# A change to a kernel

A Trainium2 kernel in Tile for eight cores. Each change is traced through the code before it is run; then its result is given, and at the end why.

## The inputs

From the reference program:

~~~python
D_MODEL = 1024
BATCH = 1
SEQ = 128
DEPTH = 2
DEC_BATCH = 1
DEC_SEQ = 1024
PAST_LEN = 128
GRID_W = 64
N_MIXERS = 2
EXPAND = 2
D_INNER = EXPAND * D_MODEL
N_HEADS = 8
HEAD_DIM = D_INNER // (2 * N_HEADS)
V_DIM = 2 * HEAD_DIM
AXIS_DIM = HEAD_DIM // 2
ROPE_BASE = 10000.0
N_FOURIER_GROUPS = 8
FOURIER_GROUP_DIM = D_INNER // N_FOURIER_GROUPS
N_FOURIER_LAYERS = (DEPTH + 1) // 2
N_ATTN_LAYERS = DEPTH // 2
Q_BLOCK = 128
EPS = 1e-6
LAMBDA_STD = 0.1
kernel_name = 'hybrid_fnet_diffattn_dit_step'
_drawn_inputs = setup_float32
def setup_float32(seed: int = 0) -> dict:
    key = jax.random.key(0)
    ks = jax.random.split(key, 19)
    nrm = jax.random.normal
    f32 = jnp.float32
    return {
        'x_prompt': nrm(ks[0], (BATCH, SEQ, D_MODEL), f32),
        'x_sample': nrm(ks[1], (DEC_BATCH, DEC_SEQ, D_MODEL), f32),
        'cache_k': nrm(ks[2], (DEC_BATCH, N_ATTN_LAYERS, PAST_LEN, N_HEADS, 2 * HEAD_DIM), f32),
        'cache_v': nrm(ks[3], (DEC_BATCH, N_ATTN_LAYERS, PAST_LEN, N_HEADS, V_DIM), f32),
        'c': nrm(ks[4], (DEC_BATCH, D_MODEL), f32),
        'c_ctx': nrm(ks[5], (D_MODEL,), f32),
        'norm_g': 1.0 + 0.01 * nrm(ks[6], (DEPTH, D_MODEL), f32),
        'w_ada': 0.5 * D_MODEL ** -0.5 * nrm(ks[7], (DEPTH, D_MODEL, 3 * D_MODEL), f32),
        'b_ada': 0.01 * nrm(ks[8], (DEPTH, 3 * D_MODEL), f32),
        'w_in_fourier': D_MODEL ** -0.5 * nrm(ks[9], (N_FOURIER_LAYERS, D_MODEL, 2 * D_INNER), f32),
        'w_out_fourier': D_INNER ** -0.5 * nrm(ks[10], (N_FOURIER_LAYERS, D_INNER, D_MODEL), f32),
        'w_in_attn': D_MODEL ** -0.5 * nrm(ks[11], (N_ATTN_LAYERS, D_MODEL, 4 * D_INNER), f32),
        'w_out_attn': D_INNER ** -0.5 * nrm(ks[12], (N_ATTN_LAYERS, D_INNER, D_MODEL), f32),
        'lam_q1': LAMBDA_STD * nrm(ks[13], (N_ATTN_LAYERS, HEAD_DIM), f32),
        'lam_k1': LAMBDA_STD * nrm(ks[14], (N_ATTN_LAYERS, HEAD_DIM), f32),
        'lam_q2': LAMBDA_STD * nrm(ks[15], (N_ATTN_LAYERS, HEAD_DIM), f32),
        'lam_k2': LAMBDA_STD * nrm(ks[16], (N_ATTN_LAYERS, HEAD_DIM), f32),
        'subln_g': 1.0 + 0.01 * nrm(ks[17], (N_ATTN_LAYERS, V_DIM), f32),
        'final_norm_g': 1.0 + 0.01 * nrm(ks[18], (D_MODEL,), f32),
    }
def setup_float32(seed=0):
    import zlib
    import numpy as np
    out = dict(_drawn_inputs(seed))
    spreads = {}
    factors = {'cache_k': 7.531,
     'cache_v': 6.55,
     'norm_g': 5.907,
     'b_ada': 4.032,
     'lam_q1': 64.0,
     'lam_k1': 64.0,
     'lam_q2': 7.231,
     'lam_k2': 7.907,
     'subln_g': 63.831,
     'final_norm_g': 32.638}
    for name, (base, spread) in spreads.items():
        noise = np.random.default_rng([zlib.crc32(name.encode()), seed]).standard_normal(out[name].shape)
        drawn = base * np.exp(spread * noise) if base else spread * noise
        out[name] = __import__('jax').numpy.asarray(drawn.astype(out[name].dtype))
    for name, factor in factors.items():
        out[name] = (out[name] * factor).astype(out[name].dtype)
    return out
def setup_inputs():
    return {k: jnp.asarray(v).astype(jnp.bfloat16) for k, v in setup_float32(0).items()}
~~~

## The kernel

This version passes the check below.

~~~python
import math
import numpy as np
import concourse.bass as bass
from concourse import mybir
G = [list(range(8))]
BF = mybir.dt.bfloat16
F16 = mybir.dt.float16
F32 = mybir.dt.float32
AF = mybir.ActivationFunctionType
OP = mybir.AluOpType
AX = mybir.AxisListType
EPS = 1e-6
LAM_INIT = 0.8 - 0.6 * math.exp(-0.3)
def input_shard_spec():
    eight = ("core_a", "core_b", "hbm")
    return {
        "w_ada": (None, None, eight),
        "cache_k": (None, None, None, eight, None),
        "cache_v": (None, None, None, eight, None),
    }
def _tables():
    c = np.arange(256)
    def cs(f, a, b, n):
        return f(2 * np.pi * ((a[:, None] * b[None, :]) % n) / n)
    kc = np.arange(129)
    cc = cs(np.cos, c, kc, 256)
    ss = cs(np.sin, c, kc, 256)
    tp = np.concatenate([cc, ss], 1) / 1024.0
    tm = np.concatenate([cc, -ss], 1) / 1024.0
    t = np.stack([tp, tm], 0).reshape(2, 2, 128, 258).transpose(2, 0, 1, 3)
    m = np.arange(512)
    n = np.arange(512)
    cn = cs(np.cos, m, n, 1024).reshape(4, 128, 512).transpose(1, 0, 2)
    sn = cs(np.sin, m, n, 1024).reshape(4, 128, 512).transpose(1, 0, 2)
    seq = np.stack([cn, sn], 1)
    mp = np.arange(128)
    sc = math.sqrt(1024.0 / 128.0)
    seqp = np.stack([cs(np.cos, mp, mp, 128) * sc, cs(np.sin, mp, mp, 128) * sc], 1)
    alt = ((-1.0) ** np.arange(514))[None, :]
    rows = np.repeat(np.arange(16), 64)
    cols = np.tile(np.arange(64), 16)
    inv = 10000.0 ** (-np.arange(0, 64, 2) / 64.0)
    ar, ac = rows[:, None] * inv, cols[:, None] * inv
    ang = np.concatenate([ar, ar, ac, ac], -1).T
    rope = np.stack([np.cos(ang), np.sin(ang)], 1)
    rot = np.zeros((128, 128))
    for a in (0, 64):
        for j in range(32):
            rot[a + 32 + j, a + j] = -1.0
            rot[a + j, a + 32 + j] = 1.0
    eye = np.eye(128)
    f16 = lambda x: np.ascontiguousarray(x).astype(np.float16)
    return dict(
        t=f16(t.reshape(128, -1)),
        seq=f16(seq.reshape(128, -1)),
        seqp=f16(seqp.reshape(128, -1)),
        alt=f16(alt),
        altc=f16(np.repeat(((-1.0) ** np.arange(128))[:, None], 2, 1)),
        rope=f16(rope.reshape(128, -1)),
        re=f16(np.concatenate([rot, eye], 1)),
    )
def kernel(tc, ins, outs):
    nc = tc.nc
    V, S, PE, PL, SP = nc.vector, nc.scalar, nc.tensor, nc.gpsimd, nc.sync
    T = {k: nc.inline_tensor(v, name="tab_" + k) for k, v in _tables().items()}
    from contextlib import ExitStack
    with ExitStack() as es:
        pool = es.enter_context(tc.sbuf_pool(name="main", bufs=1))
        p0g = tc.sbuf_pool(name="p0", bufs=1)
        p0 = p0g.__enter__()
        cst = p0.tile([128, 2, 8], BF, name="cst")
        wada = [p0.tile([128, 8, 384], BF, name=f"wada{l}") for l in range(2)]
        xs_ = ins["x_sample"][0].rearrange("(n t) c -> t n c", t=128)
        xt = p0.tile([128, 9, 1024], BF, name="xt")
        re = pool.tile([128, 256], F16, name="re")
        rows = p0.tile([74, 128], BF, name="rows")
        SP.dma_start(out=cst[:, 0, :], in_=ins["c_ctx"].rearrange("(p k) -> p k", k=8))
        S.dma_start(out=wada[0][:], in_=ins["w_ada"][0].rearrange("(p k) c -> p k c", k=8))
        SP.dma_start(out=cst[:, 1, :], in_=ins["c"][0].rearrange("(p k) -> p k", k=8))
        SP.dma_start(out=xt[:, 0:2, :], in_=xs_[:, 0:2, :])
        S.dma_start(out=re[:], in_=T["re"][:, :])
        S.dma_start(out=xt[:, 2:4, :], in_=xs_[:, 2:4, :])
        SP.dma_start(out=rows[0:16, :], in_=ins["norm_g"].rearrange("l (k p) -> (l k) p", p=128))
        SP.dma_start(out=rows[16:64, :], in_=ins["b_ada"].rearrange("l (k p) -> (l k) p", p=128))
        SP.dma_start(out=rows[64:72, :], in_=ins["final_norm_g"].rearrange("(k p) -> k p", p=128))
        SP.dma_start(out=rows[72:74, :], in_=ins["subln_g"][0].rearrange("(k p) -> k p", p=128))
        pid = SP.partition_id()
        wf = p0.tile([128, 8, 512], BF, name="wf")
        wfi = ins["w_in_fourier"][0].rearrange("(k p) c -> p k c", p=128)
        SP.dma_start(out=wf[:, :, 0:256], in_=wfi[:, :, bass.ds(pid * 256, 256)])
        warm = pool.tile([128, 1], F32, name="warm")
        V.memset(warm[:], 0.0)
        S.activation(warm[:], warm[:], AF.Exp)
        rot, eye = re[:, 0:128], re[:, 128:256]
        eyeb = pool.tile([128, 128], BF, name="eyeb")
        V.tensor_copy(eyeb[:], eye)
        ones = pool.tile([128, 128], BF, name="ones")
        V.memset(ones[:], 1.0)
        epsb = pool.tile([128, 1], F32, name="epsb")
        V.memset(epsb[:], EPS)
        mhalf = pool.tile([128, 80], F32, name="mhalf")
        V.memset(mhalf[:], -0.5)
        ps1 = tc.psum_pool(name="ps1", bufs=8)
        psp = ps1.__enter__()
        def bank(dt=F32, shape=(128, 512)):
            return psp.tile(list(shape), dt, name="acc", tag="acc")
        def allgather(dst, src, stream=None, pat="R p f -> S p R f"):
            with tc.collective(replica_groups=G, shared_outs=[dst], sems=1, stream=stream) as cc:
                (r,) = cc.sems
                inc = cc.remote_dma_broadcast_einops(dst, src, remote_sem=r, repeat=pat)
                cc.wait_inc(r, inc, acquire=[dst])
        def alltoall(dst, src, stream=None, pat="R p S f -> S p R f"):
            with tc.collective(replica_groups=G, shared_outs=[dst], sems=1, stream=stream) as cc:
                (r,) = cc.sems
                inc = cc.remote_dma_broadcast_einops(dst, src, remote_sem=r, rearrange=pat)
                cc.wait_inc(r, inc, acquire=[dst])
        cth = p0.tile([128, 2, 8], F32, name="cth")
        S.activation(cth[:], cst[:], AF.Tanh, scale=0.5)
        chi = p0.tile([128, 8, 2], F16, name="chi")
        V.scalar_tensor_tensor(chi[:].rearrange("p k c -> p c k"), cth[:], 1.0, cst[:], op0=OP.add, op1=OP.mult)
        def ada(l):
            a_ps = bank(F32, (128, 6))
            for j in range(3):
                for k in range(8):
                    PE.matmul(
                        a_ps[:, 2 * j : 2 * j + 2], wada[l][:, k, j * 128 : (j + 1) * 128], chi[:, k, :],
                        start=(k == 0), stop=(k == 7),
                    )
            am = pool.tile([128, 6], F32, name=f"am{l}")
            V.tensor_scalar(am[:], a_ps[:], 0.5, None, OP.mult)
            aa = pool.tile([128, 8, 6], F32, name=f"aa{l}")
            allgather(aa[:], am[:])
            return aa
        def params(l, aa):
            m = pool.tile([128, 24, 2], F32, name=f"m{l}")
            V.tensor_tensor(
                m[:], aa[:].rearrange("p r (j c) -> p (r j) c", c=2),
                gT[:, 16 + 24 * l : 40 + 24 * l].unsqueeze(2).to_broadcast([128, 24, 2]), op=OP.add,
            )
            gn = pool.tile([128, 8, 2], F32, name=f"gn{l}")
            V.scalar_tensor_tensor(
                gn[:], m[:, 8:16, :], 1.0, gT[:, 8 * l : 8 * l + 8].unsqueeze(2).to_broadcast([128, 8, 2]),
                op0=OP.add, op1=OP.mult,
            )
            return m[:, 0:8, :], gn, m[:, 16:24, :]
        ss = pool.tile([128, 9], F32, name="ss")
        ms = pool.tile([128, 9], F32, name="ms")
        rvx = pool.tile([128, 9], F32, name="rvx")
        xnA = pool.tile([128, 5, 1024], F16, name="xnA", tag="gA")
        xnB = pool.tile([128, 4, 1024], F16, name="xnB", tag="gB")
        xn = [xnA[:, 0:2], xnA[:, 2:4], xnB[:, 0:2], xnB[:, 2:4], xnA[:, 4:5]]
        def normalize(g):
            t0, t1 = 2 * g, min(2 * g + 2, 9)
            for t in range(t0, t1):
                if t % 2 == 0:
                    sq = p0.tile([128, 1024], BF, name="sqa", tag="sqa", bufs=1)
                    S.activation(sq[:], xt[:, t, :], AF.Square, accum_out=ss[:, t : t + 1])
                else:
                    sq = p0.tile([128, 1024], BF, name="sqv", tag="sqv", bufs=1)
                    V.scalar_tensor_tensor(
                        sq[:], xt[:, t, :], 1.0, xt[:, t, :], op0=OP.mult, op1=OP.mult, accum_out=ss[:, t : t + 1]
                    )
            V.tensor_scalar(ms[:, t0:t1], ss[:, t0:t1], 1.0 / 1024, EPS, OP.mult, OP.add)
            PL.tensor_tensor(rvx[:, t0:t1], ms[:, t0:t1], mhalf[:, 0 : t1 - t0], op=OP.pow)
            for t in range(t0, t1):
                V.tensor_scalar(xn[g][:, t - t0, :], xt[:, t, :], rvx[:, t : t + 1], None, OP.mult)
        hAB = pool.tile([128, 2, 8, 512], F16, name="hAB", tag="hAB")
        hA, hB = hAB[:, 0], hAB[:, 1]
        hP = pool.tile([128, 8, 128], F16, name="hP", tag="hP", bufs=1)
        normalize(0)
        normalize(1)
        aa0 = ada(0)
        def hold(dst, after):
            PL.tensor_copy(dst, after)
        late = aa0[:, 7, 0:2]
        for a in (4, 6):
            hold(xt[:, a, 0:2], late)
            SP.dma_start(out=xt[:, a : a + 2, :], in_=xs_[:, a : a + 2, :])
        hold(wf[:, 0, 256:258], late)
        SP.dma_start(out=wf[:, :, 256:512], in_=wfi[:, :, bass.ds(pid * 256 + 2048, 256)])
        hold(xt[:, 8, 0:2], late)
        SP.dma_start(out=xt[:, 8, :], in_=ins["x_prompt"][0])
        tt = p0.tile([128, 2, 2, 258], F16, name="tt")
        hold(tt[:, 0, 0, 0:2], late)
        SP.dma_start(out=tt[:].rearrange("p a b c -> p (a b c)"), in_=T["t"][:, :])
        seq = p0.tile([128, 2, 4, 512], F16, name="seq")
        hold(seq[:, 0, 0, 0:2], late)
        SP.dma_start(out=seq[:].rearrange("p a b c -> p (a b c)"), in_=T["seq"][:, :])
        seqp = p0.tile([128, 2, 128], F16, name="seqp")
        hold(seqp[:, 0, 0:2], late)
        SP.dma_start(out=seqp[:].rearrange("p a b -> p (a b)"), in_=T["seqp"][:, :])
        alt = p0.tile([1, 514], F16, name="alt")
        hold(alt[:, 0:2], late[0:1])
        SP.dma_start(out=alt[:], in_=T["alt"][:, :])
        altc = p0.tile([128, 2], F16, name="altc")
        hold(altc[:, 0:2], late)
        SP.dma_start(out=altc[:], in_=T["altc"][:, :])
        hold(wada[1][:, 0, 0:2], late)
        SP.dma_start(out=wada[1][:], in_=ins["w_ada"][1].rearrange("(p k) c -> p k c", k=8))
        xa = p0.tile([80, 1024], BF, name="xa")
        xb = p0.tile([64, 1024], BF, name="xb")
        hold(xa[:, 0:2], late[0:80])
        SP.dma_start(out=xa[0:64, :], in_=ins["x_sample"][0][bass.ds(pid * 64, 64), :])
        SP.dma_start(out=xa[64:80, :], in_=ins["x_prompt"][0][bass.ds(pid * 16, 16), :])
        hold(xb[:, 0:2], late[0:64])
        for q in range(4):
            SP.dma_start(out=xb[16 * q : 16 * q + 16, :], in_=ins["x_sample"][0][bass.ds(pid * 16 + 512 + 128 * q, 16), :])
        wof = pool.tile([128, 16, 1024], BF, name="wof", tag="W32")
        for q in range(4):
            hold(wof[:, 4 * q, 0:2], late)
            SP.dma_start(out=wof[:, 4 * q : 4 * q + 4, :], in_=ins["w_out_fourier"][0].rearrange("(k p) c -> p k c", p=128)[:, 4 * q : 4 * q + 4, :])
        wa = pool.tile([128, 8, 4, 256], BF, name="wa", tag="W16")
        wai = ins["w_in_attn"][0].rearrange("(k p) c -> p k c", p=128)
        def load_wa(j, after):
            hold(wa[:, 0, j, 0:2], after)
            SP.dma_start(out=wa[:, :, j], in_=wai[:, :, bass.ds(pid * 256 + 2048 * j, 256)])
        rope = pool.tile([128, 2, 1024], F16, name="rope")
        hold(rope[:, 0, 0:2], late)
        SP.dma_start(out=rope[:].rearrange("p a b -> p (a b)"), in_=T["rope"][:, :])
        ck = pool.tile([128, 256], BF, name="ck")
        hold(ck[:, 0:2], late)
        SP.dma_start(out=ck[:], in_=ins["cache_k"][0, 0, :, 0, :])
        lamv = pool.tile([128, 4, 128], BF, name="lamv")
        hold(lamv[:, 0, 0:2], late)
        for j, nm in enumerate(("lam_q1", "lam_k1", "lam_q2", "lam_k2")):
            SP.dma_start(out=lamv[:, j, :], in_=ins[nm][0].partition_broadcast(128))
        subr = pool.tile([128, 256], BF, name="subr")
        hold(subr[:, 0:2], late)
        SP.dma_start(out=subr[:], in_=ins["subln_g"][0].partition_broadcast(128))
        r_ps = bank(BF, (128, 74))
        PE.transpose(r_ps[:], rows[:], eyeb[0:74, 0:74])
        gT = pool.tile([128, 74], F32, name="gT")
        V.tensor_copy(gT[:], r_ps[:])
        par = [params(0, aa0)]
        def mod0(dst, k, src, cond, n):
            sh, gn, _ = par[0]
            if n == 1 or k % 2:
                S.activation(
                    dst[:, k, :], src, AF.Identity, scale=gn[:, k, cond : cond + 1], bias=sh[:, k, cond : cond + 1]
                )
            else:
                V.tensor_scalar(
                    dst[:, k, :], src, gn[:, k, cond : cond + 1], sh[:, k, cond : cond + 1], OP.mult, OP.add
                )
        def modulate0(dst, gs, cond):
            n = sum(2 if g < 4 else 1 for g in gs)
            for k in range(8):
                ps = bank(F16, (128, n, 128))
                for j in range(n):
                    PE.transpose(ps[:, j, :], xn[gs[j // 2]][:, j % 2, k * 128 : (k + 1) * 128], eye)
                mod0(dst, k, ps[:].rearrange("p a b -> p (a b)"), cond, n)
        def warm_pe(n, lhs, rhs, getb):
            ps = getb(F32, (128, 512))
            for _ in range(n):
                PE.matmul(ps[:, 0 : rhs.shape[-1]], lhs, rhs, start=True, stop=True)
        warm_pe(9, eyeb[:], xt[:, 2, 0:512], bank)
        modulate0(hA, (0, 1), 1)
        uT = p0.tile([128, 2, 512], F16, name="uT")
        uR = p0.tile([128, 2, 514], F16, name="uR")
        uP = p0.tile([128, 2, 128], F16, name="uP")
        gS = p0.tile([128, 2, 1024], F16, name="gS")
        gP = p0.tile([128, 2, 128], F16, name="gP")
        V.memset(uR[:, :, 0:1], 0.0)
        def silu2(dst, src, n, p):
            th = p.tile([128, 512], F16, name="th", tag="th", bufs=2)
            S.activation(th[:, :n], src, AF.Tanh, scale=0.5)
            V.scalar_tensor_tensor(dst, th[:, :n], 1.0, src, op0=OP.add, op1=OP.mult)
        def project0(ci, h):
            ps = bank()
            hh = (hA, hB)[h]
            for k in range(8):
                PE.matmul(ps[:], wf[:, k, ci * 128 : (ci + 1) * 128], hh[:, k, :], start=(k == 0), stop=(k == 7))
            if ci >= 2:
                silu2(gS[:, ci - 2, h * 512 : (h + 1) * 512], ps[:], 512, p0)
            elif h == 0:
                S.copy(uT[:, ci, :], ps[:])
            else:
                V.tensor_copy(uR[:, ci, 1:513], ps[:, ::-1])
        def project0p():
            psP = bank(F32, (128, 4, 128))
            for ci in range(4):
                for k in range(8):
                    PE.matmul(psP[:, ci, :], wf[:, k, ci * 128 : (ci + 1) * 128], hP[:, k, :], start=(k == 0), stop=(k == 7))
            V.tensor_copy(uP[:], psP[:, 0:2, :])
            silu2(gP[:].rearrange("p a b -> p (a b)"), psP[:, 2:4, :].rearrange("p a b -> p (a b)"), 256, p0)
        for ci in range(4):
            project0(ci, 0)
        normalize(2)
        normalize(3)
        modulate0(hB, (2, 3), 1)
        project0(0, 1)
        project0(1, 1)
        normalize(4)
        modulate0(hP, (4,), 0)
        project0p()
        x0T = pool.tile([128, 8, 144], F32, name="x0T")
        NT = (80, 64)
        OFF = (0, 80)
        def transpose_x0(h, src):
            n = NT[h]
            p2 = bank(BF, (128, 8, n))
            for k in range(8):
                PE.transpose(p2[:, k, :], src[:, k * 128 : (k + 1) * 128], eyeb[:n, :n])
            S.copy(x0T[:, :, OFF[h] : OFF[h] + n], p2[:])
        A = p0.tile([128, 4, 512], F16, name="A")
        def spread(dst, src, parts):
            sv = src.rearrange("p (a b) -> p a b", a=2)
            dv = dst.rearrange("p (a b) -> p a b", a=4)
            V.tensor_copy(dv[:parts, 0:4:2, :], sv[:parts, :, 0:128])
            S.copy(dv[:parts, 1:4:2, :], sv[:parts, :, 128:0:-1])
        def channel_dft():
            for i in range(4):
                ps = bank(F32, (128, 258))
                for ct in range(2):
                    PE.matmul(ps[:], uT[:, ct, 128 * i : 128 * i + 128], tt[:, 0, ct, :], start=(ct == 0), stop=False)
                for ct in range(2):
                    PE.matmul(ps[:], uR[:, ct, 128 * i : 128 * i + 128], tt[:, 1, ct, :], start=False, stop=(ct == 1))
                spread(A[:, i, :], ps[:], 128)
            ps = bank(F32, (1, 258))
            for ct in range(2):
                PE.matmul(ps[:], uR[:, ct, 512:513], tt[:, 0, ct, :], start=(ct == 0), stop=(ct == 1))
            spread(Am[:], ps[:], 1)
            ps = bank(F32, (128, 258))
            for ct in range(2):
                PE.matmul(ps[:], uP[:, ct, :], tt[:, 0, ct, :], start=(ct == 0), stop=(ct == 1))
            spread(AP_[:], ps[:], 128)
        Am = p0.tile([1, 512], F16, name="Am")
        AP_ = p0.tile([128, 512], F16, name="AP_")
        channel_dft()
        P1, P2, Q1, Q2 = bank(), bank(), bank(), bank()
        for b_, (ps, c0, cs_) in enumerate(((Q1, 256, 1), (P1, 0, 0), (Q2, 384, 1), (P2, 128, 0))):
            for i in range(4):
                PE.matmul(ps[:], A[:, i, c0 : c0 + 128], seq[:, cs_, i, :], start=(i == 0), stop=(cs_ == 1 and i == 3))
            if cs_ == 0:
                PE.matmul(ps[:], Am[:, c0 : c0 + 128], alt[:, 0:512], start=False, stop=True)
        pm = bank(F32, (128, 2))
        for j in range(2):
            for i in range(4):
                PE.matmul(pm[:, j : j + 1], A[:, i, 128 * j : 128 * j + 128], altc[:, 0:1], start=(i == 0), stop=False)
            PE.matmul(pm[:, j : j + 1], Am[:, 128 * j : 128 * j + 128], alt[:, 0:1], start=False, stop=True)
        fP, fQ = bank(F32, (128, 2, 128)), bank(F32, (128, 2, 128))
        for j in range(2):
            PE.matmul(fP[:, j, :], AP_[:, 128 * j : 128 * j + 128], seqp[:, 0, :], start=True, stop=True)
            PE.matmul(fQ[:, j, :], AP_[:, 256 + 128 * j : 384 + 128 * j], seqp[:, 1, :], start=True, stop=True)
        par.append(params(1, ada(1)))
        project0(2, 1)
        project0(3, 1)
        transpose_x0(0, xa)
        transpose_x0(1, xb)
        oA = p0.tile([128, 8, 2, 80], F16, name="oA")
        oB = p0.tile([128, 8, 2, 64], F16, name="oB")
        qs = p0.tile([128, 2, 512], F16, name="qs")
        qP = p0.tile([128, 2, 128], F16, name="qP")
        S.copy(qP[:], fQ[:])
        dP = p0.tile([128, 2, 128], F16, name="dP")
        V.tensor_tensor(dP[:, 0], fP[:, 0], qP[:, 0], op=OP.subtract)
        V.tensor_tensor(dP[:, 1], fP[:, 1], qP[:, 1], op=OP.add)
        for j in range(2):
            V.tensor_tensor(
                oA[:, :, j, 64:80], dP[:, j].rearrange("p (r t) -> p r t", r=8),
                gP[:, j].rearrange("p (r t) -> p r t", r=8), op=OP.mult,
            )
        S.copy(qs[:, 0], Q1[:])
        S.copy(qs[:, 1], Q2[:])
        d = p0.tile([128, 2, 512], F16, name="d")
        e = p0.tile([128, 2, 512], F16, name="e")
        for j, ps in enumerate((P1, P2)):
            V.tensor_tensor(d[:, j], ps[:], qs[:, j], op=(OP.subtract, OP.add)[j])
            V.tensor_tensor(
                oA[:, :, j, 0:64], d[:, j].rearrange("p (r t) -> p r t", r=8),
                gS[:, j, 0:512].rearrange("p (r t) -> p r t", r=8), op=OP.mult,
            )
        rA = p0.tile([128, 8, 160], F16, name="rA")
        alltoall(rA[:], oA[:].rearrange("p s j t -> p s (j t)"), "x")
        for j in (1, 0, 2):
            load_wa(j, rA[:, 7, 0:2])
        for j, ps in enumerate((P1, P2)):
            V.tensor_copy(e[:, j, 0:1], pm[:, j : j + 1])
            V.tensor_tensor(e[:, j, 1:512], ps[:, 511:0:-1], qs[:, j, 511:0:-1], op=(OP.add, OP.subtract)[j])
            V.tensor_tensor(
                oB[:, :, j, :].rearrange("p r (q t) -> p q r t", q=4), e[:, j].rearrange("p (q r t) -> p q r t", q=4, r=8),
                gS[:, j, 512:1024].rearrange("p (q r t) -> p q r t", q=4, r=8), op=OP.mult,
            )
        rB = p0.tile([128, 8, 128], F16, name="rB")
        alltoall(rB[:], oB[:].rearrange("p s j t -> p s (j t)"), "y")
        load_wa(3, rB[:, 7, 0:2])
        x1T = pool.tile([128, 8, 144], F32, name="x1T")
        x1g = [pool.tile([128, 8, 80], F32, name="x1gA"), pool.tile([128, 8, 64], F32, name="x1gB")]
        h1m = [pool.tile([128, 8, 80], F16, name="h1A"), pool.tile([128, 8, 64], F16, name="h1B")]
        h1g = [pool.tile([128, 2, 8, 4, 80], F16, name="hgA", tag="gA"), pool.tile([128, 8, 8, 64], F16, name="hgB", tag="gB")]
        sh1, gn1, gt1 = par[1]
        shb = pool.tile([128, 8, 80], F16, name="shb")
        PL.tensor_copy(shb[:, :, 0:64], sh1[:, :, 1:2].to_broadcast([128, 8, 64]))
        PL.tensor_copy(shb[:, :, 64:80], sh1[:, :, 0:1].to_broadcast([128, 8, 16]))
        SEG = {0: (0, 80, ((0, 64, 1), (64, 80, 0))), 1: (80, 64, ((0, 64, 1),)), 2: (80, 48, ((0, 48, 1),)), 3: (128, 16, ((0, 16, 1),))}
        def outproj(ch, ct, w, src, gate, xin, xout, sq, getbank):
            off, n, parts = SEG[ch]
            r = src[:].rearrange("p r (j t) -> p (r j) t", j=2)
            ps = getbank(F32, (128, n))
            for k in range(16):
                PE.matmul(ps[:], w[:, k, ct * 128 : (ct + 1) * 128], r[:, k, :], start=(k == 0), stop=(k == 15))
            for a, b, cond in parts:
                V.scalar_tensor_tensor(
                    xout[:, ct, off + a : off + b], ps[:, a:b], gate[:, ct, cond : cond + 1],
                    xin[:, ct, off + a : off + b], op0=OP.mult, op1=OP.add,
                )
            S.activation(sq[:, ct, 0:n], xout[:, ct, off : off + n], AF.Square)
        def rstd(ch, sq, getbank, p):
            n = SEG[ch][1]
            st = getbank(F32, (80, 1))
            for k in range(8):
                PE.matmul(st[:n], sq[:, k, 0:n], ones[:, 0:1], start=(k == 0), stop=(k == 7))
            ms = p.tile([80, 1], F32, name="oms1", tag="oms1", bufs=2)
            S.activation(ms[:n], st[:n], AF.Sqrt, bias=epsb[:n], scale=1.0 / 1024)
            rv = p.tile([80, 1], F32, name="orv1", tag="orv1", bufs=2)
            V.reciprocal(rv[:n], ms[:n])
            return rv
        wsq = pool.tile([128, 1], F32, name="wsq")
        V.tensor_scalar(wsq[:], gS[:, 1, 1023:1024], 0.0, 1.0, OP.mult, OP.add)
        S.activation(wsq[:], wsq[:], AF.Sqrt)
        sqx = [pool.tile([128, 8, 80], BF, name=f"sqx{h}") for h in range(2)]
        def out0(h, cts):
            for ct in cts:
                outproj(h, ct, wof, (rA, rB)[h], par[0][2], x0T, x1T, sqx[h], bank)
        def scale0(h, cts):
            for ct in cts:
                for a, b, cond in SEG[h][2]:
                    S.activation(
                        x1g[h][:, ct, a:b], x1T[:, ct, OFF[h] + a : OFF[h] + b], AF.Copy, scale=gn1[:, ct, cond : cond + 1]
                    )
        def stat0(h):
            n = NT[h]
            bc = bank(F32, (128, n))
            for k in range(8):
                PE.matmul(bc[:], ones[:], sqx[h][:, k, 0:n], start=(k == 0), stop=(k == 7))
            rs = pool.tile([128, 80], F32, name="rs", tag="rs", bufs=2)
            S.activation(rs[:, :n], bc[:], AF.Sqrt, bias=epsb[:], scale=1.0 / 1024)
            rb = pool.tile([128, 80], F32, name="rb", tag="rb", bufs=2)
            V.reciprocal(rb[:, :n], rs[:, :n])
            return rb
        def norm0(h, rb):
            n = NT[h]
            for q in range(2):
                sl = slice(4 * q, 4 * q + 4)
                V.tensor_tensor(
                    h1m[h][:, sl], x1g[h][:, sl], rb[:, :n].unsqueeze(1).to_broadcast([128, 4, n]), op=OP.mult
                )
                V.tensor_tensor(h1m[h][:, sl], h1m[h][:, sl], shb[:, sl, 0:n], op=OP.add)
                if h == 0:
                    allgather(
                        h1g[0][:, q].rearrange("p r k t -> p r (k t)"), h1m[0][:, sl].rearrange("p k t -> p (k t)"),
                        ("x", None)[q],
                    )
            if h == 1:
                allgather(h1g[1][:].rearrange("p r k t -> p r (k t)"), h1m[1][:].rearrange("p k t -> p (k t)"), "y")
        E = mybir.EngineType
        with tc.manual_schedule(engines={E.PE, E.Activation, E.DVE}):
            for ct in range(8):
                out0(0, range(ct, ct + 1))
                if ct >= 1:
                    scale0(0, range(ct - 1, ct))
            out0(1, range(0, 1))
            rb = stat0(0)
            scale0(0, range(7, 8))
            norm0(0, rb)
            for ct in range(1, 8):
                out0(1, range(ct, ct + 1))
                scale0(1, range(ct - 1, ct))
            scale0(1, range(7, 8))
            rb = stat0(1)
            S.activation(wsq[:], rb[:, 0:1], AF.Exp, scale=0.0)
            norm0(1, rb)
        p0g.__exit__(None, None, None)
        p1 = es.enter_context(tc.sbuf_pool(name="p1", bufs=1, reuse_waits="tile"))
        getbank = [bank]
        def bank2(dt=F32, shape=(128, 512)):
            return getbank[0](dt, shape)
        vt = p1.tile([128, 9, 256], BF, name="vt")
        SP.dma_start(out=vt[:, 8, :], in_=ins["cache_v"][0, 0, :, 0, :])
        woa = pool.tile([128, 16, 1024], BF, name="woa", tag="W32")
        hAB = pool.tile([128, 2, 8, 512], F16, name="hAB1", tag="hAB")
        hA, hB = hAB[:, 0], hAB[:, 1]
        hP = pool.tile([128, 8, 128], F16, name="hP", tag="hP", bufs=1)
        def copyA(q, eng):
            for k in range(4 * q, 4 * q + 4):
                (S.copy if eng is S else eng.tensor_copy)(hA[:, k, :].rearrange("p (r t) -> p r t", r=8), tokA(k))
                (S.copy if eng is S else eng.tensor_copy)(hP[:, k, :].rearrange("p (r t) -> p r t", r=8), tokP(k))
        def copyB(k, eng):
            (S.copy if eng is S else eng.tensor_copy)(hB[:, k, :].rearrange("p (q r t) -> p q r t", q=4, r=8), tokB(k))
        def tokA(k):
            return h1g[0][:, k // 4, :, k % 4, 0:64]
        def tokP(k):
            return h1g[0][:, k // 4, :, k % 4, 64:80]
        def tokB(k):
            return h1g[1][:, :, k, :].rearrange("p r (q t) -> p q r t", t=16)
        kT = p1.tile([128, 2, 1152], F16, name="kT")
        qT = p1.tile([128, 2, 1024], F16, name="qT")
        kP = p1.tile([128, 2, 128], F16, name="kP")
        qPr = p1.tile([128, 2, 128], F16, name="qPr")
        vP = p1.tile([128, 256], BF, name="vP")
        sg = p1.tile([128, 9, 256], BF, name="sg")
        kvo = p1.tile([128, 512], BF, name="kvo")
        SC = 128.0 ** -0.5
        subs = p1.tile([128, 256], F32, name="subs")
        PL.tensor_scalar(subs[:], subr[:], 0.5 * (1.0 - LAM_INIT), None, OP.mult)
        ckh = p1.tile([128, 256], F16, name="ckh")
        V.tensor_copy(ckh[:], ck[:])
        ckp = bank2(F16, (128, 2, 128))
        for c in range(2):
            PE.transpose(ckp[:, c, :], ckh[:, c * 128 : (c + 1) * 128], eye)
        V.tensor_copy(kT[:, :, 1024:1152], ckp[:])
        pending = []
        def flush():
            while pending:
                pending.pop(0)()
        def project_qk(h, which, c, ps=None, ks=range(8)):
            src = (tokA, tokB)[h]
            dst = (qT, kT)[which]
            if ps is None:
                ps = bank2()
            for k in ks:
                PE.matmul(ps[:], wa[:, k, which, c * 128 : (c + 1) * 128], src(k), start=(k == 0), stop=(k == 7))
            if 7 not in ks:
                return ps
            raw = p1.tile([128, 512], F16, name="raw", tag="raw", bufs=3)
            S.activation(raw[:], ps[:], AF.Copy, scale=(SC if which == 0 else 1.0))
            sl = slice(h * 512, h * 512 + 512)
            xc = p1.tile([128, 512], F16, name="xc", tag="xc", bufs=3)
            xs = p1.tile([128, 512], F16, name="xs", tag="xs", bufs=3)
            V.tensor_tensor(xs[:], raw[:], rope[:, 1, sl], op=OP.mult)
            V.tensor_tensor(xc[:], raw[:], rope[:, 0, sl], op=OP.mult)
            flush()
            def finish():
                p2 = bank2()
                PE.matmul(p2[:], rot, xs[:], start=True, stop=True)
                V.tensor_tensor(dst[:, c, sl], p2[:], xc[:], op=OP.add)
            pending.append(finish)
        def project_vg(i, lhs):
            ps = bank2()
            for k in range(8):
                PE.matmul(ps[:], lhs(k), wa[:, k, 2:4, :].rearrange("p a b -> p (a b)"), start=(k == 0), stop=(k == 7))
            th = p1.tile([128, 256], F16, name="tg", tag="tg", bufs=2)
            S.activation(th[:], ps[:, 256:512], AF.Tanh, scale=0.5)
            if i == 8:
                V.tensor_copy(vP[:], ps[:, 0:256])
                V.tensor_copy(kvo[:, 256:512], ps[:, 0:256])
            else:
                V.tensor_copy(vt[:, i, :], ps[:, 0:256])
            s2 = p1.tile([128, 256], F16, name="s2", tag="s2", bufs=2)
            V.scalar_tensor_tensor(s2[:], th[:], 1.0, ps[:, 256:512], op0=OP.add, op1=OP.mult)
            PL.tensor_tensor(sg[:, i, :], s2[:], subs[:], op=OP.mult)
            flush()
        lp = p1.tile([128, 2, 128], F32, name="lp")
        V.tensor_tensor(lp[:, 0], lamv[:, 0], lamv[:, 1], op=OP.mult)
        V.tensor_tensor(lp[:, 1], lamv[:, 2], lamv[:, 3], op=OP.mult)
        ls = pool.tile([128, 2], F32, name="ls")
        V.tensor_reduce(ls[:], lp[:], AX.X, OP.add)
        le = pool.tile([128, 2], F32, name="le")
        zb = p1.tile([128, 1], F32, name="zb")
        V.tensor_scalar(zb[:], wsq[:], 0.0, None, OP.mult)
        S.activation(le[:], ls[:], AF.Exp, bias=zb[:])
        nlam = pool.tile([128, 1], F32, name="nlam")
        V.tensor_tensor(nlam[:], le[:, 1:2], le[:, 0:1], op=OP.subtract)
        V.tensor_scalar(nlam[:], nlam[:], -LAM_INIT, None, OP.add)
        aoA = p1.tile([128, 8, 2, 80], BF, name="aoA")
        aoB = [p1.tile([128, 8, 2, 48], BF, name="aoB1"), p1.tile([128, 8, 2, 16], BF, name="aoB2")]
        st_ = {}
        def region(i, c):
            if i == 8:
                return st_["ps8"][:, c, :]
            return sbig[c][:, 0:1152]
        def scores(i, c):
            if not 0 <= i <= 8:
                return
            if i == 8:
                if c == 0:
                    st_["ps8"] = bank2(F32, (128, 2, 128))
                PE.matmul(region(i, c), qPr[:, c, :], kP[:, c, :], start=True, stop=True)
            else:
                jobs = ((0, 512, 0), (512, 512, 512), (1024, 128, 1024))
                for a, n, ka in jobs:
                    PE.matmul(
                        region(i, c)[:, a : a + n], qT[:, c, i * 128 : (i + 1) * 128], kT[:, c, ka : ka + n],
                        start=True, stop=True,
                    )
            nm = p1.tile([128, 1], F32, name="nm", tag="nm", bufs=4)
            V.tensor_reduce(nm[:], region(i, c), AX.X, OP.max, negate=True)
            st_[("nm", i, c)] = nm
        def expo(i, c):
            if not 0 <= i <= 8:
                return
            w = 128 if i == 8 else 1152
            p = p1.tile([128, 1152], BF, name="p", tag="p", bufs=4)
            z = p1.tile([128, 1], F32, name="z", tag="z", bufs=6)
            S.activation(p[:, 0:w], region(i, c), AF.Exp, bias=st_.pop(("nm", i, c))[:], accum_out=z[:])
            st_[("p", i, c)] = (p, z)
        def diag(i, c):
            if not 0 <= i <= 8:
                return
            p, z = st_[("p", i, c)]
            r = p1.tile([128, 1], F32, name="r", tag="r", bufs=6)
            V.reciprocal(r[:], z[:])
            dg = p1.tile([128, 128], BF, name="dg", tag="dg", bufs=5)
            PL.tensor_scalar(dg[:], eyeb[:], r[:], 1.0 if c == 0 else nlam[:], OP.mult, OP.mult)
            st_[("d", i, c)] = (p, dg)
        def combine(i, part):
            if not 0 <= i <= 8:
                return
            nt = 1 if i == 8 else 9
            (p0_, d0), (p1_, d1) = st_[("d", i, 0)], st_[("d", i, 1)]
            if part == 0:
                st_[("a", i)] = p1.tile([128, 9, 128], BF, name="aT", tag="aT", bufs=2)
            aT = st_[("a", i)]
            a, b = 4 * part, min(4 * part + 4, nt)
            ps = bank2(F32, (128, 4, 128))
            for t in range(a, b):
                PE.matmul(ps[:, t - a, :], p0_[:, t * 128 : (t + 1) * 128], d0[:], start=True, stop=False)
                PE.matmul(ps[:, t - a, :], p1_[:, t * 128 : (t + 1) * 128], d1[:], start=False, stop=True)
            S.copy(aT[:, a:b, :], ps[:, 0 : b - a, :])
        def value(i):
            if not 0 <= i <= 8:
                return
            nt = 1 if i == 8 else 9
            aT = st_.pop(("a", i))
            o = bank2(F32, (128, 256))[:]
            for t in range(nt):
                PE.matmul(o, aT[:, t, :], vP[:] if i == 8 else vt[:, t, :], start=(t == 0), stop=(t == nt - 1))
            st_[("o", i)] = o
        def head_out(i):
            if not 0 <= i <= 8:
                return
            o = st_.pop(("o", i))
            sq = p1.tile([128, 256], BF, name="osq", tag="osq", bufs=2)
            ss = p1.tile([128, 1], F32, name="oss", tag="oss", bufs=4)
            S.activation(sq[:], o, AF.Square, accum_out=ss[:])
            og = p1.tile([128, 256], BF, name="og", tag="og", bufs=3)
            V.tensor_tensor(og[:], o, sg[:, i, :], op=OP.mult)
            ms = p1.tile([128, 1], F32, name="oms", tag="oms", bufs=4)
            rv = p1.tile([128, 1], F32, name="orv", tag="orv", bufs=4)
            dr = p1.tile([128, 128], BF, name="dr", tag="dr", bufs=3)
            if i == 7:
                S.activation(ms[:], ss[:], AF.Sqrt, bias=epsb[:], scale=1.0 / 256)
                V.reciprocal(rv[:], ms[:])
                V.tensor_scalar(dr[:], eyeb[:], rv[:], None, OP.mult)
            else:
                V.tensor_scalar(ms[:], ss[:], 1.0 / 256, EPS, OP.mult, OP.add)
                PL.tensor_tensor(rv[:], ms[:], mhalf[:, 0:1], op=OP.pow)
                PL.tensor_scalar(dr[:], eyeb[:], rv[:], None, OP.mult)
            st_[("g", i)] = og, dr
        def store(i):
            if not 0 <= i <= 8:
                return
            og, dr = st_.pop(("g", i))
            tp = bank2(F32, (128, 2, 128))
            for j in range(2):
                PE.matmul(tp[:, j, :], og[:, j * 128 : (j + 1) * 128], dr[:], start=True, stop=True)
            if i == 8:
                V.tensor_copy(aoA[:, :, :, 64:80], tp[:].rearrange("p j (r t) -> p r j t", r=8))
            elif i < 4:
                V.tensor_copy(aoA[:, 2 * i : 2 * i + 2, :, 0:64], tp[:].rearrange("p j (r t) -> p r j t", r=2))
            else:
                q = (i - 4) % 3
                V.tensor_copy(
                    aoB[i // 7][:, :, :, 16 * q : 16 * q + 16], tp[:].rearrange("p j (r t) -> p r j t", r=8)
                )
        copyA(0, PL)
        early = [project_qk(0, w, c, None, range(4)) for w in (1, 0) for c in range(2)]
        for which in (1, 0):
            for c in range(2):
                project_qk(0, which, c, early.pop(0), range(4, 8))
        copyA(1, V)
        psP = bank2(F32, (128, 4, 128))
        for which in range(2):
            for c in range(2):
                for k in range(8):
                    PE.matmul(
                        psP[:, 2 * which + c, :], wa[:, k, which, c * 128 : (c + 1) * 128], tokP(k), start=(k == 0), stop=(k == 7),
                    )
        flush()
        S.activation(qPr[:], psP[:, 0:2, :], AF.Copy, scale=SC)
        V.tensor_copy(kP[:], psP[:, 2:4, :])
        for k in range(8):
            copyB(k, (PL, S)[k % 2])
        project_vg(8, lambda k: hP[:, k, :])
        kpn = bank2(F16, (128, 256))
        for c in range(2):
            PE.transpose(kpn[:, c * 128 : (c + 1) * 128], kP[:, c, :], eye)
        V.tensor_copy(kvo[:, 0:256], kpn[:])
        for i in range(2):
            project_vg(i, lambda k, i=i: hA[:, k, i * 128 : (i + 1) * 128])
        for c in range(2):
            scores(8, c)
            expo(8, c)
            diag(8, c)
        for i in range(2, 4):
            project_vg(i, lambda k, i=i: hA[:, k, i * 128 : (i + 1) * 128])
        combine(8, 0)
        value(8)
        head_out(8)
        for c in range(2):
            project_qk(1, 1, c)
        project_vg(4, lambda k: hB[:, k, 0:128])
        store(8)
        flush()
        kvg = pool.tile([128, 8, 512], BF, name="kvg", tag="gA")
        allgather(kvg[:], kvo[:])
        SP.dma_start(out=outs[2][0, 0], in_=kvg[:, :, 0:256])
        SP.dma_start(out=outs[3][0, 0], in_=kvg[:, :, 256:512])
        for q in range(4):
            hold(woa[:, 4 * q, 0:2], kvg[:, 7, 510:512])
            SP.dma_start(out=woa[:, 4 * q : 4 * q + 4, :], in_=ins["w_out_attn"][0].rearrange("(k p) c -> p k c", p=128)[:, 4 * q : 4 * q + 4, :])
        ps1.__exit__(None, None, None)
        ps2g = tc.psum_pool(name="ps2", bufs=1, reuse_waits="tile")
        ps2 = ps2g.__enter__()
        getbank[0] = lambda dt, shape: ps2.tile(list(shape), dt, name="b2", tag="b2", bufs=2)
        sbig = [ps2.tile([128, 1536], F32, name=f"s{c}") for c in range(2)]
        scores(0, 0)
        scores(0, 1)
        expo(0, 0)
        diag(0, 0)
        expo(0, 1)
        scores(1, 0)
        for i in range(1, 4):
            project_vg(4 + i, lambda k, i=i: hB[:, k, i * 128 : (i + 1) * 128])
        for c in range(2):
            project_qk(1, 0, c)
        flush()
        ar = [p1.tile([128, 8, 2 * SEG[c][1]], BF, name=f"ar{c}") for c in (0, 2, 3)]
        ao = [aoA, aoB[0], aoB[1]]
        x2T = p1.tile([128, 8, 144], F32, name="x2T")
        sq2 = [p1.tile([128, 8, SEG[c][1]], BF, name=f"sq2{c}") for c in (0, 2, 3)]
        todo = []
        def exchange(z):
            alltoall(ar[z][:], ao[z][:].rearrange("p s j t -> p s (j t)"), "xyx"[z])
        def project_out(z, cts, gb=None):
            for ct in cts:
                outproj((0, 2, 3)[z], ct, woa, ar[z], gt1, x1T, x2T, sq2[z], gb or bank2)
        def project_out_small(z, qs=(0, 1)):
            off, n, _ = SEG[(0, 2, 3)[z]]
            r = ar[z][:].rearrange("p r (j t) -> p (r j) t", j=2)
            sl = slice(off, off + n)
            tm = p1.tile([128, 8, n], F32, name=f"tm{z}", tag=f"tm{z}")
            for q in qs:
                ps = bank2(F32, (128, 4, n))[:]
                cs_ = slice(4 * q, 4 * q + 4)
                for c in range(4):
                    ct = 4 * q + c
                    for k in range(16):
                        PE.matmul(ps[:, c, :], woa[:, k, ct * 128 : (ct + 1) * 128], r[:, k, :], start=(k == 0), stop=(k == 15))
                V.tensor_tensor(tm[:, cs_], ps, gt1[:, cs_, 1:2].to_broadcast([128, 4, n]), op=OP.mult)
                V.tensor_tensor(x2T[:, cs_, sl], tm[:, cs_], x1T[:, cs_, sl], op=OP.add)
                S.activation(sq2[z][:, cs_], x2T[:, cs_, sl], AF.Square)
        def final_scale(z):
            off, n, _ = SEG[(0, 2, 3)[z]]
            xf = p1.tile([128, 8, 80], BF, name="xf", tag="xf", bufs=2)
            V.tensor_tensor(
                xf[:, :, :n], x2T[:, :, off : off + n], gT[:, 64:72].unsqueeze(2).to_broadcast([128, 8, n]), op=OP.mult
            )
            st_[("xf", z)] = xf
        def final(z):
            ch = (0, 2, 3)[z]
            off, n, _ = SEG[ch]
            xf = st_.pop(("xf", z))
            tp = bank2(BF, (80, 8, 128))
            if z > 0:
                for k in range(8):
                    PE.transpose(tp[:n, k, :], xf[:, k, :n], eyeb[:])
            rv = rstd(ch, sq2[z], bank2, p1)
            if z == 0:
                for k in range(8):
                    PE.transpose(tp[:n, k, :], xf[:, k, :n], eyeb[:])
            y = p1.tile([80, 1024], BF, name=f"y{z}")
            V.tensor_scalar(y[:n, 0:512], tp[:n, 0:4].rearrange("p a b -> p (a b)"), rv[:n], None, OP.mult)
            S.activation(y[:n, 512:1024], tp[:n, 4:8].rearrange("p a b -> p (a b)"), AF.Copy, scale=rv[:n])
            yg = pool.tile([80, 8, 1024], BF, name=f"yg{z}", tag=("W16", "hAB", "W32")[z])
            allgather(yg[:n], y[:n], (None, "y", "x")[z])
            if z == 0:
                SP.dma_start(out=outs[1][0][0:512].rearrange("(r t) c -> t r c", t=64), in_=yg[0:64])
                SP.dma_start(out=outs[0][0].rearrange("(r t) c -> t r c", t=16), in_=yg[64:80])
            else:
                for q in range(n // 16):
                    r0 = 512 + 128 * (q if z == 1 else 3)
                    SP.dma_start(
                        out=outs[1][0][r0 : r0 + 128].rearrange("(r t) c -> t r c", t=16), in_=yg[16 * q : 16 * q + 16]
                    )
        def warm_sqrt():
            w = p1.tile([128, 1], F32, name="wsq2")
            V.tensor_scalar(w[:], st_[("p", 7, 1)][1][:], 0.0, 1.0, OP.mult, OP.add)
            S.activation(w[:], w[:], AF.Sqrt)
        E = mybir.EngineType
        with tc.manual_schedule(engines={E.PE, E.Activation, E.DVE, E.Pool}):
            for i in range(7):
                nxt = i + 1
                diag(i, 1)
                head_out(i - 1)
                scores(nxt, 1)
                expo(nxt, 0)
                diag(nxt, 0)
                if i == 5:
                    exchange(0)
                combine(i, 0)
                combine(i, 1)
                scores(i + 2 if i < 6 else -1, 0)
                combine(i, 2)
                expo(nxt, 1)
                store(i - 1)
                value(i)
            diag(7, 1)
            head_out(6)
            warm_sqrt()
            ps2g.__exit__(None, None, None)
            ps3 = es.enter_context(tc.psum_pool(name="ps3", bufs=1, reuse_waits="tile"))
            getbank[0] = lambda dt, shape: ps3.tile(list(shape), dt, name="b3", tag="b3", bufs=8)
            project_out(0, range(0, 1))
            for part in range(3):
                combine(7, part)
            project_out(0, range(1, 2))
            store(6)
            value(7)
            exchange(1)
            project_out(0, range(2, 5))
            head_out(7)
            store(7)
            exchange(2)
            project_out(0, range(5, 8))
            final_scale(0)
            project_out_small(1, (0,))
            final(0)
            project_out_small(1, (1,))
            final_scale(1)
            project_out_small(2)
            final(1)
            final_scale(2)
            final(2)
~~~

## The check

Each version is built for the chip and then run in the instruction-level simulator with its race detector on. The run must end, and the outputs must be finite and agree with the reference within bounds. A version can fail by a data race, a semaphore race, a deadlock, NaN or inf, wrong values, a read of memory that it has not written, or a refusal by the build. The simulator fills memory that was never written with NaN and refuses most reads of bytes that still belong to an earlier tile. Tile gives a tile its slot at its first write; tiles of one tag take their slots in the order in which the code first writes them, while other ready work may be reordered; a deadlock over slots is found when the kernel is built.

## Change 1, to the kernel above

~~~diff
--- before.py
+++ after.py
@@ -2,6 +2,7 @@
 import numpy as np
 import concourse.bass as bass
 from concourse import mybir
+from concourse.replica_groups import PhysicalAddress, get_dma_mask_from_physical, logical_to_physical_core_id
 G = [list(range(8))]
 BF = mybir.dt.bfloat16
 F16 = mybir.dt.float16
@@ -114,6 +115,21 @@
                 (r,) = cc.sems
                 inc = cc.remote_dma_broadcast_einops(dst, src, remote_sem=r, rearrange=pat)
                 cc.wait_inc(r, inc, acquire=[dst])
+        def gather(dst, src, stream=None):
+            with tc.collective(replica_groups=G, shared_outs=[dst], sems=1, stream=stream) as cc:
+                (r,) = cc.sems
+                for arm in tc.SwitchCoreId([mybir.EngineType.Pool], n=128):
+                    me = arm.logical % 8
+                    phys = [logical_to_physical_core_id(arm.logical - me + p) for p in range(8)]
+                    to = PhysicalAddress.from_phys(phys[0])
+                    masks = [get_dma_mask_from_physical(p, phys[0]) for p in phys[1:]]
+                    if me:
+                        cc.remote_dma(
+                            dst[:, me], src, remote_sem=r, pid=to.pnc, routing_id=to.rid, dma_engine_mask=masks[me - 1]
+                        )
+                    else:
+                        cc.wait_entry_barrier(synchronizes=[dst])
+                        cc.wait_inc(r, sum(m.bit_count() for m in masks), acquire=[dst])
         cth = p0.tile([128, 2, 8], F32, name="cth")
         S.activation(cth[:], cst[:], AF.Tanh, scale=0.5)
         chi = p0.tile([128, 8, 2], F16, name="chi")
@@ -773,7 +789,8 @@
             V.tensor_scalar(y[:n, 0:512], tp[:n, 0:4].rearrange("p a b -> p (a b)"), rv[:n], None, OP.mult)
             S.activation(y[:n, 512:1024], tp[:n, 4:8].rearrange("p a b -> p (a b)"), AF.Copy, scale=rv[:n])
             yg = pool.tile([80, 8, 1024], BF, name=f"yg{z}", tag=("W16", "hAB", "W32")[z])
-            allgather(yg[:n], y[:n], (None, "y", "x")[z])
+            V.tensor_copy(yg[:n, 0], y[:n])
+            gather(yg[:n], y[:n], (None, "y", "x")[z])
             if z == 0:
                 SP.dma_start(out=outs[1][0][0:512].rearrange("(r t) c -> t r c", t=64), in_=yg[0:64])
                 SP.dma_start(out=outs[0][0].rearrange("(r t) c -> t r c", t=16), in_=yg[64:80])
~~~

### Trace

1. Hunks in order.
   - Import: `PhysicalAddress`, `get_dma_mask_from_physical`, `logical_to_physical_core_id`. No buffer is touched.
   - New helper `gather(dst, src, stream)`: one collective, one semaphore `r`, a switch over 128 core ids on Pool, `me = arm.logical % 8`. Seven arms of each eight issue one `cc.remote_dma` into `dst[:, me]`; the eighth waits.
   - `final(z)`: `allgather(yg[:n], y[:n], ...)` becomes `V.tensor_copy(yg[:n, 0], y[:n])` plus `gather(...)`. It touches yg0 (tag W16), yg1 (tag hAB), yg2 (tag W32) and y0 to y2. No PSUM bank, shape or SP store is altered.

2. Names and arms. For logical core 11, `me` = 3 and `phys` covers logical 8 to 15. `to` is built from `phys[0]`. `masks` has seven entries, for p = 1 to 7, and `masks[me - 1]` is at index 0 for me = 1, 2 for me = 3 and 6 for me = 7. The indices agree. With the eight cores of `G`, me is 0 to 7.

3. Does the local copy fit its engine and shapes? y is [80, 1024] BF, so `y[:n]` is [n, 1024]. yg is [80, 8, 1024], so `yg[:n, 0]` is also [n, 1024], with n = 80, 48, 16. Both are in SBUF, start at partition 0 and are bf16: a legal VectorE copy. The right half of y is written by `S.activation(y[:n, 512:1024], ...)` and the left by VectorE. The copy waits for ScalarE, whose activation needs only `tp` and `rv`, both issued earlier, so no cycle arises.

4. Slots. The copy is now the first write of yg.
   - yg0: 8*1024*2 = 16384 bytes per partition, against wa at 8*4*256*2 = 16384. The last readers of wa are the Q and V/gate projections before the attention loop, earlier in PE order.
   - yg1: 16384 against hAB1 at 2*8*512*2 = 16384. Its readers are `project_vg` calls before the loop.
   - yg2: 16384 in woa's slot of 16*1024*2 = 32768. The last reader is `project_out_small(2)`, written before `final(2)`.
   VectorE is under a manual schedule, and none of these releases waits on VectorE work after the copy. The slot deadlock suspicion closes here. Space does not grow.

5. Semaphore count. Each sender uses mask `masks[me - 1]`, and core 0 waits for `sum(m.bit_count() for m in masks)`, the total over the same seven masks. If a remote DMA adds one per engine in its mask, which the printed lines imply but helper bodies do not show, the wait is met only when all seven have landed. Each member of the sum is needed, so no partial set passes the wait. On cores 1 to 7 `r` gets no increment and no wait.

6. Could a remote write reach core 0's slot while core 0 still uses the earlier tile? Core 0 has `cc.wait_entry_barrier(synchronizes=[dst])`. The sending arms print no barrier; whether `cc.remote_dma` takes one itself is in code left out. Core 0's local copy goes to index 0 and the senders write 1 to 7, so their bytes are disjoint. No race is shown by these lines.

7. Who writes yg on core 0 before the stores? Index 0 comes from VectorE, indices 1 to 7 from the remote writes, and `acquire=[dst]` ties the wait to later readers. For z = 0 the store reads `yg[0:64]` and `yg[64:80]`, all eight indices: 80 partitions written, 80 read. For z = 1, q = 0, 1, 2 reads partitions 0 to 47 of 48. For z = 2, q = 0 reads 0 to 15 of 16. Core 0 is complete.

8. Who writes yg on core 3?
   - Index 0: `V.tensor_copy(yg[:n, 0], y[:n])`, which is core 3's own y, not core 0's.
   - Index 3: `cc.remote_dma(dst[:, me], src, ... pid=to.pnc ...)` has its destination on core 0, because `to` comes from `phys[0]`. Core 3's memory is not written.
   - Indices 1, 2, 4 to 7: no line. The removed `allgather` delivered every core's part to every core, and its receive wait ran everywhere.
   The arm with `if me:` has no `wait_inc` either. So on cores 1 to 7 only 1024 of 8192 columns per partition are written.

9. Does anything keep cores 1 to 7 from reading those bytes? The stores stand outside the switch: `if z == 0: SP.dma_start(out=outs[1][0][0:512].rearrange(...), in_=yg[0:64])`. The test is on z, not on the core, so every core issues it on SP. On core 3 the source includes `yg[0:64, 1:8]`, bytes 2048 to 16383 of the W16 slot. Those bytes last held wa (`load_wa` filled all of it), so they still belong to an earlier tile. `shared_outs=[dst]` may give the scheduler a write to order against, but it moves no data on a sending core.

10. The same for the later calls. For z = 1, `yg[16 * q : 16 * q + 16]` reads indices 1 to 7 over hAB1's bytes, which `copyB` and `copyA` filled. For z = 2 it reads over woa's bytes. yg0's stores come first.

11. If such a read were let through, cores 1 to 7 would put their own tokens into the r = 0 rows and bf16 weights into the other seven. That matters only if those cores' outputs are compared, which no printed line says. The stale read precedes any comparison.

12. Weighing. Copy, slots, masks and count hold, and core 0's result is complete. The riskiest access is the z = 0 store on cores 1 to 7. It is certain on every schedule, because no instruction there writes indices 1 to 7. The forecast is a refused read of bytes still holding wa's data. The remaining chance of a pass rests on the check treating the declared shared output as written and looking only at core 0.

Verdict before the run: it reads memory that it has not written, or goes out of bounds (chance of passing: 23 in 100).

### Result

The version read memory that it had not written, or went out of bounds.

~~~text
concourse.bass_interp.WorkerFailure: Worker process crashed during simulation: 3 (exit code 1), 4 (exit code 1), 7 (exit code 1)
Worker 3 raised RuntimeError: Attempt to read data for sbuf tensor yg0_2448 (id: 326) accessed memory that's potentially conflicting with
- wa_238 (line 228, id: 41)
(The other workers' errors are in this exception's `raised`, and on stderr.)
~~~

## Trying a fix

Step 9 found this fault. Worker 3 reads `yg0_2448` where the bytes still belong to `wa_238`, the earlier W16 tile; workers 4 and 7 also crashed, their texts cut. Only core 0 receives the parts, so the repair lets only core 0 store, for z = 0, 1 and 2.

~~~diff
--- before.py
+++ after.py
@@ -792,13 +792,15 @@
             V.tensor_copy(yg[:n, 0], y[:n])
             gather(yg[:n], y[:n], (None, "y", "x")[z])
-            if z == 0:
-                SP.dma_start(out=outs[1][0][0:512].rearrange("(r t) c -> t r c", t=64), in_=yg[0:64])
-                SP.dma_start(out=outs[0][0].rearrange("(r t) c -> t r c", t=16), in_=yg[64:80])
-            else:
-                for q in range(n // 16):
-                    r0 = 512 + 128 * (q if z == 1 else 3)
-                    SP.dma_start(
-                        out=outs[1][0][r0 : r0 + 128].rearrange("(r t) c -> t r c", t=16), in_=yg[16 * q : 16 * q + 16]
-                    )
+            for arm in tc.SwitchCoreId([mybir.EngineType.SP], n=128):
+                if arm.logical % 8 == 0:
+                    if z == 0:
+                        SP.dma_start(out=outs[1][0][0:512].rearrange("(r t) c -> t r c", t=64), in_=yg[0:64])
+                        SP.dma_start(out=outs[0][0].rearrange("(r t) c -> t r c", t=16), in_=yg[64:80])
+                    else:
+                        for q in range(n // 16):
+                            r0 = 512 + 128 * (q if z == 1 else 3)
+                            SP.dma_start(
+                                out=outs[1][0][r0 : r0 + 128].rearrange("(r t) c -> t r c", t=16), in_=yg[16 * q : 16 * q + 16]
+                            )
         def warm_sqrt():
             w = p1.tile([128, 1], F32, name="wsq2")
~~~

Cores 1 to 7 issue no store from yg, so their missing indices are never read, while core 0 still waits for its seven parts before it stores. No tile or semaphore is added. The new risks are the switch on SP beside the one on Pool, and the check itself: if it compares every core, outs[0] and outs[1] on cores 1 to 7 are unwritten and fail. That second possibility weighs most. Chance of passing: 52 in 100.

The patched version passed the check.

The run confirms that `yg` may be left partly unwritten where nothing reads it, and that the switch on `SP` builds; it was not run on a chip. The patch cures the fault and keeps the gather to one core. It gives up the stores to `outs[0]` and `outs[1]` on cores 1 to 7; the pass shows that the check does not need them, which settles the forecast's doubt. All three calls share the mended loop.

## Why change 1 failed

The deciding rule, that bytes still belonging to an earlier tile may not be read, comes from the stated check. A count tells a reader when it may start; the top-up at the join releases the sending cores' stores without moving any data. Before the change `allgather` protected these stores, because it filled every index of `yg` on every core.

On a chip (not run) cores 1 to 7 of the failing version would send stale bytes to their `outs`. Whether that damages the result depends on whether `outs` is shared or per core, which is not printed.

The trace in hindsight. The forecast of the trace was right, by the right cause; steps 8 and 9 decided it.
Step 5 is false in "On cores 1 to 7 `r` gets no increment and no wait": the join pads those arms up to core 0's total, and the stores after it wait for that.
Step 11 is false in "bf16 weights into the other seven": this holds for z = 0 and z = 2, but for z = 1 the `hAB` slot holds F16 activations from `copyA` and `copyB`.
Step 12's doubt is settled: declaring `shared_outs=[dst]` does not make the bytes count as written on a sender.
Step 5's increment per engine and step 6's entry barrier rest on left-out helper code. The patched version keeps those lines and passes, so the simulator raises no objection there; the failing message does not test them.

To carry over. When an all-gather becomes a gather to one core, list for each core who writes each index of the destination, and check that every later read of an index runs only on a core where that index has been written, by its own instruction or by a remote write.
